# A change to a kernel

A Trainium2 kernel in raw Bass. Each change is traced through the code before it is run; then its result is given, and at the end why.

## The inputs

From the reference program:

~~~python
D_MODEL = 1024
BATCH = 1
SEQ = 256
DEPTH = 2
GRID_W = 64
N_HEADS = 16
HEAD_DIM = D_MODEL // N_HEADS
MAX_WIN_ROWS = 8
WIN_COLS = 16
COL_QBLOCK = 16
COL_BAND = COL_QBLOCK + WIN_COLS
NEG_INF = -1e30
CONV_WIDTH = 3
PEER_HEADS = 8
PEER_N_KEYS = 128
PEER_N_EXPERTS = PEER_N_KEYS * PEER_N_KEYS
PEER_TOPK = 16
PEER_KEY_DIM = 256
PEER_HALF_DIM = PEER_KEY_DIM // 2
PEER_TOK_CHUNK = 128
N_MIXERS = 2
RMS_EPS = 1e-6
HEAD_DIM_2 = 64
ROPE_THETA = 10000.0
NORM_EPS = 1e-6
Q_BLOCK = 128
NEG_INF_2 = -1e30
FORCE_SELECT = 1e9
NSA_HEADS = 8
NSA_KV_GROUPS = 2
NSA_HEADS_PER_GROUP = NSA_HEADS // NSA_KV_GROUPS
NSA_CMP_LEN = 32
NSA_CMP_STRIDE = 16
NSA_SEL_LEN = 64
NSA_SEL_TOPK = 16
NSA_WINDOW = 512
NSA_BRANCHES = 3
MOBA_HEADS = 8
MOBA_BLOCK = 256
MOBA_TOPK = 3
MEM_LEN = 256
MEM_HEADS = 4
RET_HEADS = 4
RET_QK_DIM = D_MODEL // RET_HEADS
RET_V_DIM = 2 * D_MODEL // RET_HEADS
RET_CHUNK = 128
NSA_Q_W = NSA_HEADS * HEAD_DIM_2
NSA_KV_W = NSA_KV_GROUPS * HEAD_DIM_2
def setup_inputs(seed=0):
    out = dict(first_inputs(seed))
    for name, value in second_inputs(seed + 1).items():
        if name != "x":
            out[name + "_2"] = value
    return out
def setup_inputs(seed=0):
    import zlib
    import numpy as np
    out = dict(_drawn_inputs(seed))
    spreads = {}
    factors = {'norm_ffn': 4.047,
     'l0_norm_g_2': 8.0,
     'l0_nsa_gate_b_2': 8.0,
     'l0_cmp_pe_k_2': 8.0,
     'l0_cmp_pe_v_2': 3.538,
     'l1_norm_g_2': 2.773,
     'l1_w_mem_kv_2': 3.07,
     'mem_norm_g_2': 8.0,
     'final_norm_g_2': 2.791}
    for name, (base, spread) in spreads.items():
        noise = np.random.default_rng([zlib.crc32(name.encode()), seed]).standard_normal(out[name].shape)
        drawn = base * np.exp(spread * noise) if base else spread * noise
        out[name] = jnp.asarray(drawn.astype(out[name].dtype))
    for name, factor in factors.items():
        out[name] = (out[name] * factor).astype(out[name].dtype)
    return out
~~~

## The kernel

This version passes the check below. Parts that the changes do not touch are left out, as marked.

~~~python
import math
from contextlib import ExitStack
import numpy as np
import concourse.bass as bass
from concourse import mybir
F32 = mybir.dt.float32
F32R = mybir.dt.float32r
BF16 = mybir.dt.bfloat16
U32 = mybir.dt.uint32
I32 = mybir.dt.int32
ALU = mybir.AluOpType
ACT = mybir.ActivationFunctionType
AX = mybir.AxisListType.X
P = 128
SEQ, D = 256, 1024
TT = SEQ // P
KT = D // P
# ... lines 18 to 23 left out
PEER_HEADS, N_KEYS, TOPK = 8, 128, 16
HP = 2 * PEER_HEADS
# ... lines 26 to 50 left out
WO_TURN, CONV_TURN, EVEN_TURN, ROWS_AFTER, ROWS_EARLY, ROWS_CONV = 30, 6, 2, 7, 2, 3
ARENA = 32768
L_QT, L_KT, L_V, L_BIAS, L_OT, L_PT = 0, 2048, 4096, 6144, 16384, 20480
P_LOW = 16384
P_QT, P_SC, P_KEYS, P_TOP = P_LOW, P_LOW + 4096, P_LOW + 8192, P_LOW + 10240
# ... lines 56 to 66 left out
UNIT = 1024
UKT = 2
RAW, SPLIT = 4, 2
# ... lines 70 to 101 left out
        self.at = {}
        self.bank, self.turn, self.own = [], [], []
        self.filled, self.told = [0] * 8, [0] * 8
        self.next = {ring: 0 for ring in self.RINGS}
    def add(self, name, count=1, own=True, ring="all"):
        for _ in range(count):
            b = self.RINGS[ring][self.next[ring] % len(self.RINGS[ring])]
            self.next[ring] += 1
            self.at.setdefault(name, []).append(len(self.bank))
            self.bank.append(b)
            self.turn.append(self.filled[b])
            self.filled[b] += 1
            self.told[b] += own
            self.own.append(self.told[b] if own else None)
    def of(self, name, k=0):
        return self.at[name][k]
# ... lines 118 to 146 left out
def even_pairs(n, lag=0):
    return [p for p, at in enumerate(EV_AT) if at + lag == n]
ODD_PLAN = {
    (0, 0): [("turn", 2)],
# ... lines 151 to 158 left out
    (10, 0): [("silu", 0), ("z", 0)], (10, 2): [("zT", 1), ("zT", 2)], (10, 3): [("z_low", 1), ("z_low", 2)],
    (11, 0): [("silu", 1), ("z", 1)], (11, 2): [("zT", 3), ("zT", 4)], (11, 3): [("z_low", 3), ("z_low", 4)],
    (12, 0): [("silu", 2), ("z", 2)], (12, 2): [("zT", 5), ("zT", 6)], (12, 3): [("z_low", 5), ("z_low", 6), ("silu", 3)],
    (13, 0): [("z", 3), ("ahead", 3), ("z_low", 7), ("z_low", 8)],
}
ODD_YT = (8, 0, 1, 2, 3, 4, 5, 6, 7)
ODD_LATE = {2: (7, 8)}
# ... lines 166 to 171 stand in the diff
NA_SCALED = 1
NA_JOINED = (20, 22, 24, 27)
NA = [(kind, a) for n in range(QKV_UNITS + 8) for kind, at in (("S", NA_S), ("T", NA_T))
      for a in range(NA_HEADS) if at[a] == n]
def na_steps(n):
    return [k for k, (kind, a) in enumerate(NA) if {"S": NA_S, "T": NA_T}[kind][a] == n]
# ... lines 178 to 181 left out
for _p, _n in enumerate(EV_AT):
    EVEN_PLAN.setdefault((_n // 4, _n % 4), []).insert(0, ("ev", _p))
for _s, _steps in enumerate(OM_STEPS):
    ODD_PLAN.setdefault((5 + (_s + 1) // 4, (_s + 1) % 4), []).extend(_steps)
def build(nc, d, out):
    ctx = ExitStack()
    with ctx:
# ... lines 189 to 196 left out
        def place(name, shape, dt=F32, at=None):
            size = math.prod(shape[1:]) * (2 if dt == BF16 else 4)
            if at is None:
                at = place_at[0]
                place_at[0] += (size + 63) // 64 * 64
            place_of[name] = at
            return nc.alloc_sbuf_tensor_at(name, list(shape), dt, offset=at)
        place_of = {}
        resid = place("resid", [P, TT, D])
        x_both = place("x_both", [P, 2, KT, SEQ], F32R)
        xh, xl = x_both[:, 0], x_both[:, 1]
        raw = place("raw", [P, RAW, UNIT])
        wh, wl = place("wh", [P, SPLIT, UNIT], F32R), place("wl", [P, SPLIT, UNIT], F32R)
        arena = place("arena", [P, ARENA])
        aux = place("aux", [P, 7456])
        ident = place("ident", [P, P])
        gains = place("gains", [P, len(NORMS), KT])
        small = place("small", [P, 64])
        convw = place("convw", [P, KT, 3])
        pos_i = place("pos_i", [P, TT], I32)
        gate_b = place("gate_b", [P, 24])
        pe_k = place("pe_k", [P, CMP_LEN])
        pe_v = place("pe_v", [P, CMP_LEN])
        w2k = place("w2k", [P, 2, HEAD])
        w2v = place("w2v", [P, HEAD])
        ret_stats = place("ret_stats", [P, RET_HEADS * TT, 2])
        bn = place("bn", [P, TT, 6])
        assert place_at[0] <= nc.sbuf_usable_end, (place_at[0], nc.sbuf_usable_end)
        def parts(name, words, tiles):
# ... lines 226 to 232 stand in the diff
        ev_out = parts("ev_out", E_YT, EVEN_OUT // P)
        od_out = [place(f"od_out_{p}", [P, ODD_OUT // P, SEQ], F32R, place_of["arena"] + 4 * words)
                  for p, words in zip("hl", (O_YT, O_YT_LOW))]
        x_in = [xh, xl]
        tail_w = [place(f"tail_w{p}", [P, SPLIT, UNIT], F32R, place_of["arena"] + 4 * (L_TAIL + k * SPLIT * UNIT))
                  for k, p in enumerate("hl")]
        tail_g = [place(f"tail_g{p}", [P, SPLIT, SEQ], F32R, place_of["arena"] + 4 * (L_TAIL + 2 * SPLIT * UNIT + k * SPLIT * SEQ))
                  for k, p in enumerate("hl")]
        warm = place("warm", [P, 512], BF16, place_of["arena"] + 4 * L_PT)
        at = place_of["aux"]
        lanes = place("lanes", [P, N_KEYS], BF16, at)
        at += 2 * N_KEYS
        weight_high = place("weight_high", [P, SEQ], F32, at)
        at += 4 * SEQ
        key_pairs = place("key_pairs", [P, SEQ, 2, 2], BF16, at)
        at += 2 * 4 * SEQ
        rest_pairs = place("rest_pairs", [P, 2, SEQ, 2], BF16, at)
        at += 2 * 4 * SEQ
        onehot = place("onehot", [P, RING, QUAD, 2, N_KEYS], BF16, at)
        at += 2 * RING * QUAD * 2 * N_KEYS
        first = place("first", [P, FIRSTS, 3, QUAD, N_KEYS], BF16, at)
        at += 2 * FIRSTS * 3 * QUAD * N_KEYS
        late = place("late", [P, 2, SEQ], F32, at)
# ... lines 256 to 260 left out
        def view(off, *shape):
            n = math.prod(shape)
            names = "abcd"[:len(shape)]
            v = arena[:, off:off + n]
            if len(shape) == 1:
                return v
            return v.rearrange(f"p ({' '.join(names)}) -> p {' '.join(names)}",
                               **{c: s for c, s in zip(names[1:], shape[1:])})
# ... lines 269 to 276 left out
        J = Jobs()
        units = []
        first_unit, chunk_end = {}, {}
        def weight(name, w, cols, order=None, chunks=None, rows=None):
            first_unit[name], chunk_end[name] = len(units), []
            for c0, n in chunks or [(c * CHUNK, min(CHUNK, cols - c * CHUNK)) for c in order or range(-(-cols // CHUNK))]:
                for k0 in (g * UKT * P for g in rows or range(w.shape[0] // (UKT * P))):
                    units.append((w[k0:k0 + UKT * P, c0:c0 + n].rearrange("(k p) n -> p k n", p=P), UKT, n))
                chunk_end[name].append(len(units))
        def weight_in(name, w, order):
            first_unit[name] = len(units)
            for c, u in order:
                units.append((w[u * UKT * P:(u + 1) * UKT * P, c * CHUNK:(c + 1) * CHUNK].rearrange("(k p) n -> p k n", p=P),
# ... lines 290 to 295 stand in the diff
            first_unit[f"down{layer}"] = len(units)
# ... lines 297 to 307 stand in the diff
        weight("even_in", d["l0_w_in_2"], EVEN_W, chunks=EVEN_COLS)
        weight("even_out", d["l0_w_out_2"], D, rows=EVEN_YT)
        weight("odd_in", d["l1_w_in_2"], ODD_W, ODD_CHUNKS)
        weight("odd_out", d["l1_w_out_2"], D, rows=ODD_YT)
        SEC = [("nsa_s", NSA_HEADS), ("nsa_w", NSA_HEADS), ("moba", MOBA_HEADS), ("mem_e", MEM_HEADS)]
        J.add("norm_attn", 2, ring="other")
        for n in range(QKV_UNITS + 8):
            if n < QKV_UNITS and n % 4 == 0:
                J.add("qkv", 2, own=False, ring="projection")
                J.add("norm_attn", 2 * (n == 0), ring="other")
            elif n == QKV_UNITS:
                J.add("wo", 4, own=False, ring="projection")
            J.add("na", len(na_steps(n)), ring="other")
            J.add("na_oT", NA_JOINED.count(n), ring="other")
# ... lines 322 to 332 stand in the diff
        J.add("norm_conv", 2, ring="projection"); J.add("conv_in", 2, own=False, ring="projection")
        J.add("norm_conv", 2, ring="projection"); J.add("rows_conv", ring="other")
        J.next["projection"] += 2
        J.add("conv_in", 10, own=False, ring="projection")
        J.add("conv_out", 4, own=False, ring="other"); J.add("norm_peer1", 2, ring="projection")
        J.next["projection"] += 2
        query_jobs(1, "other")
        J.add("norm_mem", 4, ring="projection"); J.add("mem0", 2, own=False, ring="projection")
        J.add("norm_even", 4, ring="other"); J.add("mem1", 2, own=False, ring="projection")
        def add_jobs(name, chunks, plan):
            for c in range(chunks + 1):
                if c < chunks:
                    J.add(name, 2, own=False, ring="projection")
                for u in range(KT // UKT):
                    if name == "even_in":
                        J.add("evO", len(even_pairs(4 * c + u, EV_O)), ring="other")
                        J.add("evT", 2 * len(even_pairs(4 * c + u, EV_T)), ring="other")
                    for kind, k in plan.get((c, u), ()):
                        if kind == "ev":
                            J.add("evS", 2, ring="other")
                        elif kind in ("omS", "omT", "omO"):
                            J.add(kind, 1 + (kind != "omO"), ring="other")
# ... lines 355 to 373 left out
        unit_of = {}
# ... lines 375 to 377 left out
        def bank(j):
            return banks[J.bank[j]]
# ... lines 380 to 392 left out
        read = [sem(f"bank{b}_read") for b in range(8)]
        def wait_filled(eng, j):
            if j in unit_of:
                eng.wait_ge(units_used, unit_of[j])
            else:
                eng.wait_ge(filled[J.bank[j]], J.own[j])
        def wait_read(eng, j):
            eng.wait_ge(read[J.bank[j]], J.turn[j] + 1)
# ... lines 401 to 413 left out
        hi_ready, lo_ready = sem("unit_high_ready"), sem("unit_low_ready")
        units_used = sem("units_used")
        x_whole, x_high, x_low = sem("x_whole"), sem("x_high"), sem("x_low")
# ... lines 417 to 458 left out
        def split_groups():
            order, n = {}, 0
# ... lines 461 to 466 left out
        XG = split_groups()
# ... lines 468 to 495 left out
        rows, rows_squared = aux_view(6144, SEQ), aux_view(6400, SEQ)
        x_tmp = aux_view(0, 4, 4 * P)
# ... lines 498 to 587 left out
        def _(sp):
# ... lines 589 to 592 left out
            def load(n):
                src, kts, cols = units[n]
                if n >= RAW:
                    sp.wait_ge(lo_ready, n - RAW + 1)
# ... lines 597 to 599 left out
            for kk, done in enumerate((first_landed, landed[0])):
                sp.dma_start(raw[:, 0, kk * CHUNK:(kk + 1) * CHUNK], units[0][0][:, kk, :]).then_inc(done, 16)
            load_x(1)
            n = 1
            while n < len(units):
# ... lines 605 to 609 left out
                for name in ("w_upT", "w_down"):
                    with sp.Fori(0, N_KEYS // RAW) as i:
                        for k in range(RAW):
                            sp.wait_ge(lo_ready, unit_wait(n + k - RAW + 1, i))
# ... lines 614 to 624 left out
        def _(pool):
# ... lines 626 to 659 left out
            for g in range(4):
                pool.wait_ge(units_used, 1 + 5 * g)
                pool.dma_start(na_bias[:, 4 * g:4 * g + 4], d["na_bias"][:, 4 * g:4 * g + 4])\
                    .then_inc(extra_loaded[f"bias{g}"], 16)
            def dump(name):
                if DEBUG:
                    pool.wait_ge(residual_ready, 4 * RES[name])
                    pool.dma_start(d["dbg"][RES[name] - 1], resid[:]).then_inc(sem("dbg"), 16)
            for layer, done in enumerate(("wo", "conv")):
# ... lines 669 to 674 stand in the diff
                    pool.wait_ge(up_copied, unit_wait(joined(layer, t) + 1, i))
                    pool.tensor_tensor(acts[:, bass.ds(i * 4 + t, 1), :].rearrange("p a b -> p (a b)"), halves[:, 0], halves[:, 1], ALU.add)\
                        .then_inc(up_summed, 1)
                for c0, c1 in SPANS:
                    if together(c0):
                        with pool.Fori(0, (c1 - c0) // 4) as i:
                            for t in range(c0, c0 + 4):
# ... lines 682 to 685 left out
                if layer == 1:
# ... lines 687 to 691 left out
                    pool.wait_ge(units_used, first_unit["down1"] + HALF)
# ... lines 693 to 726 left out
        def _(pe):
            at = [0]
            def take(name, k):
                j = J.of(name, k)
                assert j == at[0], (name, k, j, at[0])
                at[0] += 1
                if J.turn[j]:
                    pe.wait_ge(read[J.bank[j]], J.turn[j])
                return j
            def done(ins, j):
                ins.then_inc(filled[J.bank[j]], 1)
            unit = [0]
            def split_ready(name, n):
                pe.wait_ge(x_low, XG[name] + n)
            def norm(name, src=resid):
                for g in range(4):
                    j = take(f"norm_{name}", g)
                    t, k0 = g % 2, (g // 2) * 4
                    if g < 2:
                        pe.wait_ge(scale_ready, 2 * SCALES.index(name) + t + 1)
# ... lines 747 to 750 left out
            def turn(name, after, groups):
                for g in groups:
                    j = take(f"norm_{name}", g)
                    t, k0 = g % 2, (g // 2) * 4
                    if after:
                        pe.wait_ge(residual_ready, 4 * (RES[after] - 1) + g + 1)
                    elif g == 0:
                        pe.wait_ge(ident_loaded, 16)
                    if not after:
                        pe.wait_ge(x_loaded[g], 16)
                    for k in range(4):
                        last = pe.transpose(bank(j)[:, k * P:(k + 1) * P], resid[:, t, (k0 + k) * P:(k0 + k + 1) * P], ident[:])
                    done(last, j)
            def turn_rows(job, name):
                j = take(job, 0)
                pe.wait_ge(row_scale, ROW_SCALES.index(name) + 1)
                for t in range(TT):
                    last = pe.transpose(bank(j)[:, t * P:(t + 1) * P], token[:, t:t + 1].to_broadcast([P, P]), ident[:])
                done(last, j)
            def norm_parts(name):
                return lambda k0: split_ready(f"norm_{name}", 2 if k0 < 4 else 4)
            def project(name, forms, lhs, tiles=KT, k=0, after=lambda u: None, ready=None, by_bank=False, middle=lambda u: None):
                for form in forms:
                    js = [take(name, k), take(name, k + 1)]
                    k += 2
                    for k0 in range(0, tiles, UKT):
# ... lines 777 to 781 left out
                        if by_bank and k0 + LAST * UKT == tiles:
                            for b in range(2):
                                for i in range(LAST):
                                    w = [t[:, 0:UKT * cols].rearrange("p (k n) -> p k n", k=UKT) for t in unit_parts(n + i)]
                                    for part, xp in ((0, 0), (0, 1), (1, 0)):
                                        if b == 0 and xp == 0:
                                            pe.wait_ge((hi_ready, lo_ready)[part], n + i + 1)
                                        for kk in range(UKT):
                                            kt = k0 + i * UKT + kk
                                            last = pe.matmul(bank(js[b])[:, 0:cols], lhsT=lhs[xp][:, kt, b * P:(b + 1) * P],
                                                             rhs=w[part][:, kk, :], start=False, stop=part == 1 and kt == tiles - 1,
                                                             skip_group_check=True)
                                    if b == 1:
                                        last.then_inc(units_used, 1)
# ... lines 796 to 799 left out
                        for part in range(2):
                            if part:
                                middle(k0 // UKT)
                            if n or part:
                                pe.wait_ge((hi_ready, lo_ready)[part], n + 1)
                            for kk in range(UKT):
                                kt = k0 + kk
                                if n == 0 and part == 0:
                                    pe.wait_ge((first_weights, hi_ready)[kk], 1)
                                for xp in range(2 - part):
# ... lines 810 to 812 left out
                                    for b in range(2):
# ... lines 814 to 822 left out
                                        else:
                                            for m in range(2):
                                                f = dict(flags, start=flags["start"] and m == 0)
                                                last = pe.matmul(bank(js[b])[:, m * 256:(m + 1) * 256],
                                                                 lhsT=x[:, kt, m * P:(m + 1) * P],
                                                                 rhs=w[part][:, kk, 256:512], **f)
                        last.then_inc(units_used, 1)
                        unit[0] += 1
                        after(k0 // UKT)
            def project_in(name, lhs, order, after, ready):
                js = [take(name, k) for k in range(4)]
                tiles = max(u for c, u in order) * UKT + UKT
                for i, (c, u) in enumerate(order):
                    n = unit[0]
                    ready(u * UKT)
                    w = [t[:, n % SPLIT, :].rearrange("p (k n) -> p k n", k=UKT) for t in (wh, wl)]
                    for part in range(2):
                        pe.wait_ge((hi_ready, lo_ready)[part], n + 1)
                        for kk in range(UKT):
                            kt = u * UKT + kk
                            for xp in range(2 - part):
                                for b in range(2):
                                    last = pe.matmul(bank(js[2 * c + b])[:, :], lhsT=lhs[xp][:, kt, b * P:(b + 1) * P],
                                                     rhs=w[part][:, kk, :], start=kt == 0 and part == 0 and xp == 0,
                                                     stop=kt == tiles - 1 and part == 1, skip_group_check=True)
# ... lines 848 to 853 stand in the diff
                _, _, qT, kT, v = na_heads[a]
                if kind == "S":
                    for t in range(TT):
                        last = pe.matmul(bank(j)[:, t * SEQ:(t + 1) * SEQ], lhsT=qT[:, t * P:(t + 1) * P], rhs=kT, start=True, stop=True)
                else:
                    pe.wait_ge(na_weights, a // 2 + 1)
                    for q, (kt, t) in enumerate(weight_tiles("na")):
                        last = pe.transpose(bank(j)[:, q * P:(q + 1) * P], scores_of("na", a)[:, t, kt * P:(kt + 1) * P], ident[:])
                done(last, j)
            def na_outputs(g):
                for a in range(4 * g, 4 * g + 4):
                    wait_read(pe, J.of("na", NA.index(("T", a))))
                for i in range(2):
                    wait_read(pe, J.of("qkv", 2 * (4 + g // 2) + i))
                j = take("na_oT", g)
                for i in range(2):
                    for kt in range(TT):
                        for side in range(2):
                            a = 4 * g + 2 * i + side
                            last = pe.matmul(bank(j)[side * HEAD:(side + 1) * HEAD, i * SEQ:(i + 1) * SEQ], lhsT=na_heads[a][4][kt],
                                             rhs=turned_of("na", a)[:, TT * kt:TT * kt + TT, :].rearrange("p t q -> p (t q)"),
                                             start=kt == 0, stop=kt == TT - 1, skip_group_check=True)
                done(last, j)
            def pair_scores(name, p):
                for i in range(2):
                    j = take(name + "S", 2 * p + i)
                    family, _, qT, kT, v = pair_heads[name][2 * p + i]
                    for t in range(TT):
                        keys = key_tiles(family, t) * P
                        last = pe.matmul(bank(j)[:, t * SEQ:t * SEQ + keys], lhsT=qT[:, t * P:(t + 1) * P],
                                         rhs=kT[:, 0:keys], start=True, stop=True)
                    done(last, j)
            def pair_turned(name, p):
                for i in range(2):
                    n = head_base[name] + 2 * p + i
                    j = take(name + "T", 2 * p + i)
                    pe.wait_ge(weights_ready, n + 1)
                    for q, (kt, t) in enumerate(weight_tiles(pair_heads[name][2 * p][0])):
# ... lines 892 to 894 left out
            def pair_outputs(name, p):
                j = take(name + "O", p)
                for i in range(2):
                    wait_read(pe, turned_at(name, p, i))
                    family, _, qT, kT, v = pair_heads[name][2 * p + i]
                    for t in range(TT):
                        n = key_tiles(family, t)
                        for kt in range(n):
                            last = pe.matmul(bank(j)[:, (i * TT + t) * HEAD:(i * TT + t + 1) * HEAD],
                                             lhsT=turned_of(name, head_base[name] + 2 * p + i)[:, weight_tiles(family).index((kt, t)), :],
# ... lines 905 to 931 stand in the diff
                def up(t, i=0):
                    n, b = u0 + t, t % 2
                    w = [x[:, n % SPLIT, :].rearrange("p (k e) -> p k e", k=KT) for x in (wh, wl)]
                    if t >= 2 and together(t - 2):
                        pe.wait_ge(up_copied, unit_wait(joined(layer, t - 1), i))
                    elif t >= 2:
                        pe.wait_ge(gelu_done, unit_wait(N_KEYS * layer + t - 1, i))
                    if together(t):
                        pe.wait_ge(hi_ready, unit_wait(n + 1, i))
                        for k in range(KT):
                            pe.matmul(banks[b].rearrange("p (a b) -> p a b", a=2), lhsT=w[0][:, k, :], rhs=x_both[:, :, k, :],
                                      start=k == 0, stop=False, skip_group_check=True)
                        pe.wait_ge(lo_ready, unit_wait(n + 1, i))
                        for k in range(KT):
                            last = pe.matmul(banks[b][:, 0:SEQ], lhsT=w[1][:, k, :], rhs=xh[:, k, :], start=False, stop=k == KT - 1,
                                             skip_group_check=True)
                        last.then_inc(units_used, 1)
                        return
                    for part in range(2):
                        pe.wait_ge((hi_ready, lo_ready)[part], unit_wait(n + 1, i))
                        for k in range(KT):
# ... lines 953 to 955 left out
                    last.then_inc(units_used, 1)
                def down(t, i=0, start=False, stop=False):
                    n = d0 + t
                    g = [x[:, t % SPLIT, :] for x in (gh, gl)]
                    for part in range(2):
                        pe.wait_ge((hi_ready, lo_ready)[part], unit_wait(n + 1, i))
# ... lines 962 to 970 left out
                    last.then_inc(units_used, 1)
# ... lines 972 to 1024 left out
                for h, tiles in enumerate((TAIL, TAIL_SECOND)):
                    for t in tiles:
                        g = gated_parts(layer, t)
                        for part, w in enumerate(unit_parts(d0 + t)):
                            if h == 0:
                                pe.wait_ge((hi_ready, lo_ready)[part], d0 + t + 1)
# ... lines 1031 to 1036 left out
                        if h == 1:
                            last.then_inc(units_used, 1)
# ... lines 1039 to 1043 left out
            def even_steps(c, u):
                for kind, k in EVEN_PLAN.get((c, u), ()):
# ... lines 1046 to 1078 left out
                    elif kind == "cmp_S" and k == 0:
                        js = [take("cmp_S", a) for a in range(2)]
# ... lines 1081 to 1243 left out
            for c in range(2):
                project("even_out", "N", ev_out, EVEN_OUT // P, k=2 * c, ready=lambda k0: split_ready("even_yT", k0 // 2 + 1),
                        after=out_unit)
# ... lines 1247 to 1251 left out
            for c in range(2):
                project("odd_out", "N", od_out, ODD_OUT // P, k=2 * c, ready=lambda k0: split_ready("odd_yT", k0 // 2 + 1),
                        after=odd_out_unit, by_bank=c == 1)
            assert at[0] == len(J.bank)
        @block.scalar
        def _(act):
# ... lines 1258 to 1260 left out
            def evac(dst, j, src=None, func=ACT.Copy, scale=1.0):
                wait_filled(act, j)
                act.activation(dst, bank(j)[:, :] if src is None else src, func, scale=scale).then_inc(read[J.bank[j]], 1)
                wait_read(act, j)
            issued = [0]
            def high(n, i=0):
                kts, cols = (1, UNIT) if units[n] is None else units[n][1:]
                act.wait_ge(landed[n % RAW], i * 16 + 16 * (n // RAW + 1))
                if n in free_after:
                    act.wait_ge(units_used, free_after[n])
                elif n >= SPLIT and n not in kept and n not in ending:
                    act.wait_ge(units_used, unit_wait(n - SPLIT + 1, i))
                act.activation(unit_parts(n)[0][:, 0:kts * cols], raw[:, n % RAW, 0:kts * cols], ACT.Copy)\
                    .then_inc(hi_ready, 1)
            def highs(end, ahead=SPLIT):
                while issued[0] < min(end + ahead, len(units)):
                    high(issued[0])
                    issued[0] += 1
            def split_x(name, dst, count_=4, whole=None, some=None):
                for g in range(count_) if some is None else some:
                    n = XG[name] + g
                    if whole is None:
                        j = J.of(name, g)
                        wait_filled(act, j)
                        act.activation(dst[0][:, 2 * g:2 * g + 2, :].rearrange("p a b -> p (a b)"), bank(j)[:, :],
                                       ACT.Copy).then_inc(x_high, 1)
                    else:
                        act.wait_ge(x_whole, whole(g)[0])
                        act.activation(whole(g)[1], whole(g)[2], ACT.Copy).then_inc(x_high, 1)
            def norm_split(name, dst=x_in, some=None):
                t0 = SPLITS.index(name) * 4
                def whole(g):
                    t, k0 = g % 2, (g // 2) * 4
                    return (t0 + g + 1, dst[0][:, k0:k0 + 4, t * P:(t + 1) * P],
                            x_tmp[:, g].rearrange("p (k q) -> p k q", k=4))
                split_x(name if name.startswith("rescaled") else f"norm_{name}", dst, whole=whole, some=some)
            def squared_part(after, p):
                c, t = p // 2, p % 2
                if after:
                    act.wait_ge(residual_ready, 4 * (RES[after] - 1) + p + 1)
# ... lines 1301 to 1320 left out
            def na_step(k):
                kind, a = NA[k]
                if kind == "T":
                    evac(turned_of("na", a).rearrange("p a b -> p (a b)"), J.of("na", k))
# ... lines 1325 to 1336 left out
                        row = scores_of(name, n)[:, t, 0:key_tiles(family, t) * P]
                        ins = act.activation(row, row, ACT.Exp, bias=pair_top[:, n % 4, t:t + 1],
                                             accum_out=sums_of(name, n)[:, t:t + 1])
                    ins.then_inc(weights_ready, 1)
            def pair_turned(name, p):
                for i in range(2):
                    w = len(weight_tiles(pair_heads[name][2 * p][0])) * P
# ... lines 1344 to 1359 stand in the diff
                    t, q = k // 4, k % 4
                    evac(sc[:, t, 4 * q:4 * q + 4, :].rearrange("p a b -> p (a b)"), J.of(f"scores{layer}", k),
                         scale=token[:, t:t + 1])
                u0, d0 = first_unit[f"up{layer}"], first_unit[f"down{layer}"]
                assert issued[0] == u0 + SPLIT
                def gelu(t, i=0):
                    act.wait_ge(units_used, unit_wait(u0 + t + 1, i))
                    dst = acts[:, bass.ds(i * 4 + t, 1), :].rearrange("p a b -> p (a b)")
                    act.activation(dst, banks[t % 2][:, 0:SEQ], ACT.Gelu).then_inc(gelu_done, 1)
                def copy_halves(t, i=0):
                    act.wait_ge(units_used, unit_wait(u0 + t + 1, i))
# ... lines 1371 to 1377 left out
                def two(t, i=0):
                    for k in (t, t + 1):
                        copy_halves(k, i)
                        high(u0 + k + SPLIT, i)
# ... lines 1382 to 1410 left out
                def late_gelu(t):
                    n = QUAD * quads_before(t)
                    act.wait_ge(units_used, u0 + t + 1)
# ... lines 1414 to 1435 left out
                def gated_high(t, i=0):
                    if d0 + t in free_after:
                        act.wait_ge(units_used, free_after[d0 + t])
                    elif (t >= SPLIT or not isinstance(i, int)) and d0 + t not in kept:
                        act.wait_ge(units_used, unit_wait(d0 + t - SPLIT + 1, i))
# ... lines 1441 to 1543 left out
            def first_weights_high(kk, done):
                act.wait_ge((first_landed, landed[0])[kk], 16)
                act.activation(wh[:, 0, kk * CHUNK:(kk + 1) * CHUNK], raw[:, 0, kk * CHUNK:(kk + 1) * CHUNK], ACT.Copy).then_inc(done, 1)
# ... lines 1547 to 1560 left out
            for n in range(QKV_UNITS + 8):
                highs(first_unit["qkv"] + n + 1)
                c = n // 4
                if n % 4 == 3 and c in (4, 5):
                    act.wait_ge(row_scale, ROW_SCALES.index("attn") + 1)
# ... lines 1566 to 1576 left out
            conv = first_unit["conv_in"]
# ... lines 1578 to 1587 left out
            for h in range(2):
# ... lines 1589 to 1593 left out
                for g in range(2 * h, 2 * h + 2):
                    act.wait_ge(conv_ready, g + 1)
                    act.activation(conv_out[0][:, 2 * g:2 * g + 2], view(C_Y, KT, SEQ)[:, 2 * g:2 * g + 2], ACT.Copy)\
                        .then_inc(x_high, 1)
# ... lines 1598 to 1621 left out
            for c in range(len(EVEN_COLS) + 1):
                for u in range(KT // UKT):
                    if c < len(EVEN_COLS):
# ... lines 1625 to 1627 left out
                        if u == KT // UKT - 1:
                            c0, n = EVEN_COLS[c]
                            if c == 0:
                                act.wait_ge(row_scale, ROW_SCALES.index("even") + 1)
# ... lines 1632 to 1637 left out
            for c, cols in enumerate(ODD_CHUNKS):
                for u in range(KT // UKT):
                    highs(first_unit["odd_in"] + KT // UKT * c + u + 1)
                    if u == KT // UKT - 1:
                        if c == 0:
                            act.wait_ge(row_scale, ROW_SCALES.index("odd") + 1)
# ... lines 1644 to 1651 left out
            for t in range(TT):
                squared_part("odd", 2 + t)
                act.wait_ge(row_scale, ROW_SCALES.index("final") + 1 + t)
# ... lines 1655 to 1660 left out
        def _(dve):
# ... lines 1662 to 1667 left out
            def read_out(ins, j):
                ins.then_inc(read[J.bank[j]], 1)
# ... lines 1670 to 1672 left out
            def low(n, i=0):
                kts, cols = (1, UNIT) if units[n] is None else units[n][1:]
                dve.wait_ge(hi_ready, unit_wait(n + 1, i))
                hi, lo = unit_parts(n)
                tt(lo[:, 0:kts * cols], raw[:, n % RAW, 0:kts * cols], hi[:, 0:kts * cols].bitcast(F32), ALU.subtract)\
                    .then_inc(lo_ready, 1)
            def lows(end, ahead=SPLIT):
                while issued[0] < min(end + ahead, len(units)):
                    low(issued[0])
                    issued[0] += 1
            def split_low(name, dst, count_, some=None):
                for g in range(count_) if some is None else some:
                    n, j = XG[name] + g, J.of(name, g)
                    dve.wait_ge(x_high, n + 1)
# ... lines 1687 to 1690 left out
            def row_scales(name):
                dve.wait_ge(row_scale, ROW_SCALES.index(name) + 1)
# ... lines 1693 to 1699 left out
            def whole(name, g):
                j = J.of(f"norm_{name}", g)
                k0 = (g // 2) * 4
# ... lines 1703 to 1707 left out
            def lower(name, g, dst):
                t, k0 = g % 2, (g // 2) * 4
                x0 = XG[name if name.startswith("rescaled") else f"norm_{name}"]
                dve.wait_ge(x_high, x0 + g + 1)
                tell(tt(dst[1][:, k0:k0 + 4, t * P:(t + 1) * P], turned(g),
                        dst[0][:, k0:k0 + 4, t * P:(t + 1) * P].bitcast(F32), ALU.subtract), x_low, x0 + g + 1)
            def rescale(layer, g):
                t, j = g % 2, J.of(f"rows{layer}")
                wait_filled(dve, j)
                rows = bank(j)[:, t * P:(t + 1) * P].unsqueeze(1).to_broadcast([P, 4, P])
# ... lines 1718 to 1752 left out
            def na_scores(steps):
                for a in steps:
                    j = J.of("na", NA.index(("S", a)))
                    wait_filled(dve, j)
                    read_out(stt(scores_of("na", a), bank(j)[:, :].rearrange("p (t k) -> p t k", t=TT), 1.0, na_bias[:, a], ALU.mult, ALU.add), j)
                for a in steps:
                    tell(dve.tensor_reduce(small[:, 8 + (a % 4) * 2:10 + (a % 4) * 2], scores_of("na", a), AX, ALU.max, negate=True),
                         scores_shifted, a + 1)
            def na_scale(p):
                a = 2 * p
                dve.wait_ge(weights_ready, a + 2)
                step(dve.reciprocal(pair_scale, na_sums[:, a:a + 2]))
                weights = na_s[:, a % 6:a % 6 + 2]
# ... lines 1766 to 1780 stand in the diff
                def advance():
                    low(u0 + tile[0])
                    tile[0] += 1
                    spent[0] = 0
                    for t in range(TT):
                        if tile[0] == SUM_TILES[t]:
# ... lines 1787 to 1827 left out
                def after(m):
                    dve.wait_ge(dve_step, m)
# ... lines 1830 to 1874 left out
                for t in range(TT):
# ... lines 1876 to 1909 left out
                    for i in range(2):
# ... lines 1911 to 1913 left out
                        for h0 in range(0, PEER_HEADS, PEER_HEADS // 2):
                            some = by_head[:, h0:h0 + PEER_HEADS // 2]
# ... lines 1916 to 1954 left out
                def gated_low(t, i=0):
# ... lines 1956 to 1958 left out
                    tt(lo, src, hi.bitcast(F32), ALU.subtract).then_inc(g_low, 1)
# ... lines 1960 to 2021 left out
                def add_down(c, t):
                    if c == 0:
                        dve.wait_ge(half_done, layer + 1)
                    else:
                        dve.wait_ge(units_used, d0 + N_KEYS)
# ... lines 2027 to 2079 left out
            for n in range(QKV_UNITS + 8):
# ... lines 2081 to 2093 left out
                if n % 4 == 3 and c < 4:
                    by_token = rows.unsqueeze(1).to_broadcast([P, 2, SEQ])
                    for k in range(2):
                        j, i = J.of("qkv", 2 * c + k), 4 * (c // 2) + 2 * k
                        wait_filled(dve, j)
                        pair = bank(j)[:, :].rearrange("p (a b) -> p a b", a=2)
# ... lines 2100 to 2111 left out
            conv = first_unit["conv_in"]
# ... lines 2113 to 2115 left out
            for h in range(2):
                for k in range(2):
                    lows(conv + 12 * h + 4 + k)
                    wait_read(dve, J.of("conv_in", 6 * h + k))
                    pair = cT[:, 4 * h + 2 * k:4 * h + 2 * k + 2, :]
# ... lines 2121 to 2134 left out
                for k in range(2):
                    g, j = 2 * h + k, J.of("conv_in", 6 * h + 4 + k)
                    pair = y[:, 2 * g:2 * g + 2]
# ... lines 2138 to 2140 left out
                for g in range(2 * h, 2 * h + 2):
                    n = XG["conv"] + g + 1
                    dve.wait_ge(x_high, n)
# ... lines 2144 to 2195 left out
            def even_steps(c, u):
                for kind, k in EVEN_PLAN.get((c, u), ()):
# ... lines 2198 to 2215 left out
                    elif kind == "cmp_blocks":
                        j, kv, pe_sb = J.of("even_T", k), "vk"[k], (pe_v, pe_k)[k]
                        wait_filled(dve, j)
                        for r in range(2):
                            rows = slice(r * HEAD, (r + 1) * HEAD)
# ... lines 2221 to 2296 left out
            def pair_scores(name, p):
                slots = pair_of(ev_s, p)
                for i in range(2):
# ... lines 2300 to 2309 left out
                    ins.then_inc(read[J.bank[j]], 1)
# ... lines 2311 to 2353 left out
            def odd_steps(c, u):
                for kind, k in ODD_PLAN.get((c, u), ()):
# ... lines 2356 to 2375 left out
                    elif kind == "ret_O":
                        js = [J.of("ret_O", TT * k + t) for t in range(TT)]
                        for t in range(TT):
                            wait_filled(dve, js[t])
# ... lines 2380 to 2423 left out
            def sum_squares(t):
                dve.wait_ge(squared, 4 * ROW_SCALES.index("final") + 3 + t)
                stt(small[:, 4 + t:5 + t], small[:, 2 * t:2 * t + 1], D * EPS, small[:, 2 * t + 1:2 * t + 2], ALU.add, ALU.add)\
                    .then_inc(final_summed, 1)
            def scaled(t):
                dve.wait_ge(row_scale, ROW_SCALES.index("final") + 1 + t)
# ... lines 2430 to 2503 left out
~~~

## The check

Each version is built for the chip and then run in the instruction-level simulator with its race detector on. The run must end, and the outputs must be finite and agree with the reference within bounds. A version can fail by a data race, a semaphore race, a deadlock, NaN or inf, wrong values, a read of memory that it has not written, or a refusal by the build. The simulator fills memory that was never written with NaN and refuses most reads of bytes that still belong to an earlier tile.

## Change 1, to the kernel above

~~~diff
--- before.py
+++ after.py
@@ -166,6 +166,7 @@
 CONV_CHUNKS = (2, 4, 0, 3, 5, 1)
 QKV_CHUNKS = (0, 2, 1, 3, 4, 5)
 WO_ORDER = ((0, 0), (1, 0), (0, 1), (1, 1), (0, 2), (0, 3), (1, 2), (1, 3))
+QUERY_ORDER = ((0, 0), (1, 0), (0, 1), (1, 1)) + tuple((c, h) for c in range(2, 8) for h in range(2))
 QKV_UNITS = 24
 NA_S = tuple(9 + a // 2 * 2 for a in range(NA_HEADS))
 NA_T = tuple(NA_S[a] + 2 + a % 2 for a in range(NA_HEADS))
@@ -226,7 +227,8 @@
             size = tiles * SEQ
             return [place(f"{name}_{p}", [P, tiles, SEQ], F32R, place_of["arena"] + 4 * (words + k * size))
                     for k, p in enumerate("hl")]
-        x_raw = parts("x_raw", 0, KT)
+        x_raw_both = place("x_raw_both", [P, 2, KT, SEQ], F32R, place_of["arena"])
+        x_raw = [x_raw_both[:, 0], x_raw_both[:, 1]]
         na_out = parts("na_out", L_OT, KT)
         conv_out = parts("conv_out", C_YT, KT)
         mem_in_T = parts("mem_in", E_T, KT)
@@ -290,6 +292,11 @@
                               UKT, CHUNK))
             chunk_end[name] = [first_unit[name] + max(i for i, (c, u) in enumerate(order) if c == chunk) + 1
                                for chunk in range(2)]
+        def weight_joined(name, w, order):
+            first_unit[name] = len(units)
+            for c, h in order:
+                units.append((w[h * 4 * P:(h + 1) * 4 * P, c * SEQ:(c + 1) * SEQ].rearrange("(k p) n -> p k n", p=P), 4, SEQ))
+            chunk_end[name] = [first_unit[name] + order.index((c, 1)) + 1 for c in range(8)]
         def experts(layer):
             first_unit[f"up{layer}"] = len(units)
             units.extend([None] * N_KEYS)
@@ -297,11 +304,11 @@
             units.extend([None] * N_KEYS)
         weight("qkv", d["attn_w_qkv"], 3 * D, QKV_CHUNKS)
         weight_in("wo", d["attn_w_o"], WO_ORDER)
-        weight("query0", d["peer_w_query"][0], 2048)
+        weight_joined("query0", d["peer_w_query"][0], QUERY_ORDER)
         experts(0)
         weight("conv_in", d["conv_w_in"], 3 * D, CONV_CHUNKS)
         weight_in("conv_out", d["conv_w_out"], WO_ORDER)
-        weight("query1", d["peer_w_query"][1], 2048)
+        weight_joined("query1", d["peer_w_query"][1], QUERY_ORDER)
         experts(1)
         weight("mem0", d["l0_w_mem_kv_2"], 512)
         weight("mem1", d["l1_w_mem_kv_2"], 512)
@@ -322,11 +329,11 @@
             J.add("rows_attn", n == ROWS_EARLY, ring="other")
             J.add("norm_peer0", 2 * (n == WO_TURN), ring="other")
         def query_jobs(layer, ring):
-            for k in range(4):
-                J.add(f"query{layer}", 2, own=False, ring="projection")
-                if k == 0:
+            for i, (c, h) in enumerate(QUERY_ORDER):
+                J.add(f"query{layer}", 2 * (h == 0), own=False, ring="projection")
+                if i == 0:
                     J.add(f"norm_peer{layer}", 2, ring=ring)
-                elif k == ROWS_AFTER // 4:
+                elif i == ROWS_AFTER:
                     J.add(f"rows{layer}", ring="other")
             J.add(f"scores{layer}", 8, ring="other"); J.add(f"idxT{layer}", 2, ring="other")
         query_jobs(0, "other")
@@ -669,6 +676,11 @@
                 row_scales(f"peer{layer}")
                 pool.dma_start(view(P_KEYS, HP, N_KEYS), d["keysT"][layer])\
                     .then_inc(extra_loaded["keys"], 16)
+                for g in range(4):
+                    t, k0 = g % 2, (g // 2) * 4
+                    pool.wait_ge(x_high, XG[f"rescaled{layer}"] + g + 1)
+                    pool.tensor_tensor(xl[:, k0:k0 + 4, t * P:(t + 1) * P], x_tmp[:, g].rearrange("p (k q) -> p k q", k=4),
+                                       xh[:, k0:k0 + 4, t * P:(t + 1) * P].bitcast(F32), ALU.subtract).then_inc(x_low, 1)
                 pool.wait_ge(x_low, XG[f"rescaled{layer}"] + 4)
                 pool.dma_start(lanes[:], d["c_lanes"].partition_broadcast(P)).then_inc(extra_loaded["lanes"], 16)
                 def sum_halves(t, i=0):
@@ -848,6 +860,28 @@
                     last.then_inc(units_used, 1)
                     unit[0] += 1
                     after(i)
+            def project_joined(name, x, order, after, ready):
+                js = {}
+                for i, (c, h) in enumerate(order):
+                    n = unit[0]
+                    if h == 0:
+                        js[c] = [take(name, 2 * c), take(name, 2 * c + 1)]
+                    ready(4 * h)
+                    w = [t[:, n % SPLIT, :].rearrange("p (k n) -> p k n", k=4) for t in (wh, wl)]
+                    for part in range(2):
+                        pe.wait_ge((hi_ready, lo_ready)[part], n + 1)
+                        for k in range(4):
+                            for m in range(2):
+                                to = bank(js[c][m])
+                                if part == 0:
+                                    pe.matmul(to.rearrange("p (a b) -> p a b", a=2), lhsT=w[0][:, k, m * P:(m + 1) * P],
+                                              rhs=x[:, :, 4 * h + k, :], start=h == 0 and k == 0, stop=False, skip_group_check=True)
+                                else:
+                                    last = pe.matmul(to[:, 0:SEQ], lhsT=w[1][:, k, m * P:(m + 1) * P], rhs=x[:, 0, 4 * h + k, :],
+                                                     start=False, stop=h == 1 and k == 3, skip_group_check=True)
+                    last.then_inc(units_used, 1)
+                    unit[0] += 1
+                    after(i)
             def na_step(k):
                 kind, a = NA[k]
                 j = take("na", k)
@@ -905,27 +939,26 @@
                                              rhs=v[kt], start=(kt == 0), stop=(kt == n - 1))
                 done(last, j)
             def peer(layer):
-                for c in range(4):
-                    def after(u):
-                        if 4 * c + u == 0:
-                            turn(f"peer{layer}", ("wo", "conv")[layer], (2, 3))
-                        elif 4 * c + u == ROWS_AFTER:
-                            turn_rows(f"rows{layer}", f"peer{layer}")
-                    project(f"query{layer}", "T", x_raw, k=2 * c, after=after, ready=norm_parts(f"peer{layer}"))
+                def after(i):
+                    if i == 0:
+                        turn(f"peer{layer}", ("wo", "conv")[layer], (2, 3))
+                    elif i == ROWS_AFTER:
+                        turn_rows(f"rows{layer}", f"peer{layer}")
+                project_joined(f"query{layer}", x_raw_both, QUERY_ORDER, after, norm_parts(f"peer{layer}"))
                 qT = view(P_QT, HP, SEQ)
                 keys = view(P_KEYS, HP, N_KEYS)
                 pe.wait_ge(extra_loaded["keys"], 16 * (layer + 1))
                 for k in range(8):
                     t, q = k // 4, k % 4
                     j = take(f"scores{layer}", k)
-                    for i in range(2):
-                        wait_read(pe, J.of(f"query{layer}", 2 * q + i))
+                    for i in range(4):
+                        wait_read(pe, J.of(f"query{layer}", 4 * q + i))
                     for i in range(4):
                         last = pe.matmul(bank(j)[:, i * P:(i + 1) * P], lhsT=qT[:, 4 * q + i, t * P:(t + 1) * P],
                                          rhs=keys[:, 4 * q + i, :], start=True, stop=True)
                     done(last, j)
                 u0, d0 = first_unit[f"up{layer}"], first_unit[f"down{layer}"]
-                for k in range(4, 8):
+                for k in range(12, 16):
                     wait_read(pe, J.of(f"query{layer}", k))
                 split_ready(f"rescaled{layer}", 4)
                 q0 = QUADS * layer
@@ -1344,16 +1377,13 @@
                     j = turned_at(name, p, i)
                     evac(turned_of(name, head_base[name] + 2 * p + i).rearrange("p a b -> p (a b)")[:, 0:w], j, bank(j)[:, 0:w])
             def peer(layer):
-                qT = view(P_QT, HP, SEQ)
                 query = first_unit[f"query{layer}"]
-                for k in range(8):
-                    if k == 4:
-                        norm_split(f"rescaled{layer}", some=(0, 1))
-                        for ahead in (2, 3, 4):
-                            highs(query + ROWS_AFTER + ahead)
-                        norm_split(f"rescaled{layer}", some=(2, 3))
-                    highs(unit_of[J.of(f"query{layer}", k)])
-                    evac(qT[:, 2 * k:2 * k + 2, :].rearrange("p a b -> p (a b)"), J.of(f"query{layer}", k))
+                highs(query + ROWS_AFTER + 1)
+                norm_split(f"rescaled{layer}", some=(0, 1))
+                for ahead in (2, 3, 4):
+                    highs(query + ROWS_AFTER + ahead)
+                norm_split(f"rescaled{layer}", some=(2, 3))
+                highs(first_unit[f"up{layer}"])
                 sc = view(P_SC, TT, HP, N_KEYS)
                 act.wait_ge(row_scale, ROW_SCALES.index(f"peer{layer}") + 1)
                 for k in range(8):
@@ -1766,15 +1796,25 @@
                 tell(tt(weights, weights, pair_scale.unsqueeze(3).to_broadcast([P, 2, TT, SEQ]), ALU.mult), na_weights, p + 1)
             def peer(layer):
                 u0, d0 = first_unit[f"up{layer}"], first_unit[f"down{layer}"]
-                at = first_unit[f"query{layer}"] + ROWS_AFTER + 1
-                lows(at)
+                qT, query = view(P_QT, HP, SEQ), first_unit[f"query{layer}"]
+                summed_to = [0]
+                def queries(end):
+                    for n in range(summed_to[0] + 1, end + 1):
+                        if query + n in chunk_end[f"query{layer}"]:
+                            c = chunk_end[f"query{layer}"].index(query + n)
+                            for k in (2 * c, 2 * c + 1):
+                                j = J.of(f"query{layer}", k)
+                                wait_filled(dve, j)
+                                dve.tensor_reduce(qT[:, k, :], bank(j)[:, :].rearrange("p (a b) -> p b a", a=2), AX, ALU.add).then_inc(read[J.bank[j]], 1)
+                        lows(query + n)
+                    summed_to[0] = end
+                queries(ROWS_AFTER + 1)
                 for pair in ((0, 1), (2, 3)):
                     for g in pair:
                         rescale(layer, g)
-                    lows(at + 1 + pair[0])
-                    for g in pair:
-                        lower(f"rescaled{layer}", g, x_in)
-                    lows(at + 2 + pair[0])
+                    queries(ROWS_AFTER + 2 + pair[0])
+                    queries(ROWS_AFTER + 3 + pair[0])
+                queries(len(QUERY_ORDER))
                 lows(u0)
                 sc = view(P_SC, TT, HP, N_KEYS)
                 spent, tile, turned_to = [0], [SPLIT], [0]
~~~

### Trace

1. Hunks in order.
- `QUERY_ORDER`: 16 pairs (c, h).
- `x_raw_both` [P,2,8,256] F32R at arena word 0 replaces two `parts`.
- `weight_joined`: units [P,4,256]; `chunk_end` has 8 entries; used for query0 and query1.
- `query_jobs`: 16 jobs per layer on ring "projection"; `rows` job at i == 7.
- Pool: four subtracts writing `xl`, waiting `x_high`, incrementing `x_low`.
- PE: `project_joined`; `wait_read` indices become 4q+i and 12..15.
- ACT: `qT` evacuation removed, only `highs` and `norm_split` remain.
- DVE: `queries` reduces banks into `qT`; the `lower` calls for `rescaled` are removed.

2. Layout. The old high part sat at word 0, the low part at word 2048 (8×256). `x_raw_both[:, 1]` starts at word 2048, so the bytes are the same and end at 4096, below `P_QT` = 16384. `norm_split` and `lower` write through `x_raw`, now slices of the tensor that PE reads. A unit is 4×256 = 1024 = `UNIT` words; the count stays 16 (before: 4 chunks × 4 units of 2×512), so `first_unit` of `up` does not move.

3. Chunk ends, relative to `query`: `order.index((c,1)) + 1` gives c0→3, c1→4, c2→6, c3→8, … c7→16. Job 2c+m holds columns c·256+m·128, which is `qT[:, 2c+m]`. `unit_of` is filled in left-out lines, as is `RINGS`.

4. Job order. J: i=0 query×2, norm_peer×2; i=1 query×2; i=4, 6 query×2; i=7 rows; i=8..14 even, query×2. PE: `take` at h == 0, `after(0)` takes norm groups 2, 3, `after(7)` takes rows. The sequences match, so the `assert` in `take` holds. Sixteen jobs instead of eight shift the ring by 8; the qkv, wo and `js` uses indicate a ring of 4, for which the phase is kept.

5. Matmuls. Part 0 writes [128, 2, 256] = 512 fp32, one bank; `rhs=x[:, :, 4*h+k, :]` steps 2048 elements inside the partition, F32R in SBUF like `lhsT`. `start` is set only at h=0, k=0, and that matmul covers the whole bank and all four quadrants. Each m has its own job and bank, so no second start clears an open group. Columns 0:256 collect wh·xh + wl·xh, columns 256:512 wh·xl; the DVE reduce over `a` adds the halves, with one PSUM input and fp32 output.

6. Bank reuse with a ring of 4: c0 and c1 hold four banks; c2 at unit 4 waits `read` for c0. DVE `queries`: n=1 `lows(query+1)` issues lows to query+2; n=3 waits fill (`units_used` ≥ query+3, needing low query+2, issued), reduces, then issues low query+4. n=4 needs low query+3, issued at n=2. At n=16 the fill needs low query+15, issued at n=14. ACT's high n waits `units_used` ≥ n−1, which these supply.

7. Rescale chain. `queries(8)` ends with c3 reduced and lows through query+9. `rescale(0)` waits the rows job, taken after unit 7. ACT `highs(query+8)` issues through query+9, then `norm_split` (0,1) waits `x_whole`. DVE pair (0,1) runs `queries(9)`, `queries(10)`: low query+10 needs high query+10, issued after `norm_split`, which needs only rescale 0, 1, already issued. Pair (2,3): rescale 2, 3 precede low query+12; ACT highs reach query+13 before `norm_split` (2,3), and high query+13 needs `units_used` ≥ query+12, low query+11, issued in `queries(10)`. No cycle. ACT `highs(u0)` leaves `issued` at u0+2, satisfying its assert.

8. Pool data. Group g waits `x_high` ≥ XG+g+1, so `xh` is written; ACT waited `x_whole` first, so `x_tmp` is written too. All operands are SBUF, starting at partition 0, each core on its own partitions. The four writes to `xl` cover disjoint (k0, t) blocks. The old contents of `xl` are overwritten as late as the DVE `lower` did, behind the same `x_high` wait. The `lanes` DMA overwrites aux words 0.., which are `x_tmp`, after `x_low` ≥ XG+4; see step 9 for whose increments those are.

9. `x_low` now has two incrementing engines. Can a wait be met by the wrong one? Before the Pool increments: norm groups 2, 3 were lowered on DVE before PE's unit 2 (`ready(4)` waits XG[norm]+4), and unit 7 → rows → rescale → ACT → Pool follows. The norm increments are therefore ordered before Pool's. After: the next DVE increment belongs to a later stage, behind PE's `split_ready(rescaled, 4)`. The total stays four. Waits on the rescaled range ask only for XG+4, the full count, so the order among the Pool increments does not matter. The removed `lower` used `tell(..., x_low, x0+g+1)`; its body is left out, and whether it keeps a running count is not visible.

10. Waits removed with DVE `lower`. It gave DVE a wait on `x_high` up to XG+4, ordering ACT's and its own reads of `x_tmp` (aux words 0..2047) before later DVE work. DVE's selection stage may write aux (`weight_high`, `key_pairs` start at byte 256). Does anything order Pool's read of `x_tmp` before such writes? ACT's reads: `norm_split` (2,3) precedes the score evacuations on ACT's queue, and each `evac` ends in `wait_read`. Pool's reads: DVE has no printed wait on `x_low`. The PE chain: `idxT` jobs are taken after `split_ready(rescaled, 4)`, since the eight score takes precede that line and `idxT` follows them in J. DVE writes that come after an `idxT` fill are thus behind Pool. `weight_high` is [P, SEQ] and `key_pairs` [P, SEQ, 2, 2], token in the free dimension, the transposed layout that `idxT` yields. `advance` issues low(u0+2), which needs high u0+2, `units_used` ≥ u0+1, again behind `split_ready`. The lines that first write aux in selection (1787–1954) are left out.

11. Waits removed with ACT `evac`. `qT` writes now come from DVE with `then_inc(read)`; PE waits `wait_read` on jobs 4q..4q+3 before reading `qT[:, 4q+i]`: q=0 jobs 0–3, q=3 jobs 12–15. In layer 0, the last earlier users of arena words 16384..20479 (`L_OT`, the `wo` operand) were PE reads before unit query+3, which `wait_filled` covers; DVE's own low writes there precede PE's use by `x_low`. `read[b]` gets DVE increments, each separated from the previous tenant's by PE's `take` wait. Jobs 12–15 are the last four ring users, as 4–7 were, guarding the banks `up` reuses.

12. Pool order: the subtracts follow `row_scales` and the keys DMA, so neither the rows job nor the scores wait behind them. The same-engine neighbours write disjoint bytes. `lows(u0)` after `queries(16)` issues nothing.

13. Weighing. No certain fault is found: job order, flags, counts and wait chains close. The riskiest new access is Pool's read of `x_tmp` against DVE's later aux writes; PE's `split_ready(f"rescaled{layer}", 4)` ahead of `idxT` and `up` closes it for the visible paths, with some selection lines unseen. A data race there is the possible failure, then a semaphore complaint on `x_low`. The forecast is a pass.

Verdict before the run: it passes the check (chance of passing: 66 in 100).

### Result

The version passed the check. It also gave the right result on a Trainium2 chip.

## Why change 1 passed

A near version read memory that it had not written, or went out of bounds:

~~~text
RuntimeError: Attempt to read data for sbuf tensor x_raw_both_70 (id: 27) accessed memory that's potentially conflicting with
  - x_raw_h_68 (line 204, 
~~~

From that version to this one:

~~~diff
--- before.py
+++ after.py
@@ -228,6 +228,6 @@
             return [place(f"{name}_{p}", [P, tiles, SEQ], F32R, place_of["arena"] + 4 * (words + k * size))
                     for k, p in enumerate("hl")]
-        x_raw = parts("x_raw", 0, KT)
         x_raw_both = place("x_raw_both", [P, 2, KT, SEQ], F32R, place_of["arena"])
+        x_raw = [x_raw_both[:, 0], x_raw_both[:, 1]]
         na_out = parts("na_out", L_OT, KT)
         conv_out = parts("conv_out", C_YT, KT)
~~~

The weakest place is the tensor under which the query input is written and read. `project_joined` reads high and low parts in one operand, `rhs=x[:, :, 4 * h + k, :]`, with `x` = `x_raw_both`, [P, 2, 8, 256] at arena word 0. The line `x_raw = [x_raw_both[:, 0], x_raw_both[:, 1]]` makes whatever writes through `x_raw` write that same tensor: words 0..2047 high, 2048..4095 low. The calls that pass `x_raw` to the writers are left out.

The near version kept `x_raw = parts("x_raw", 0, KT)`, which places `x_raw_h` and `x_raw_l` over the same 4096 words as separate tensors. The writers filled those, and PE read through `x_raw_both`, under which nothing had been written. The message names this pair: a read of `x_raw_both_70` conflicting with `x_raw_h_68`. The rule comes from the check and the message: most reads of bytes that still belong to another tensor are refused, this one among them. The addresses coincide, so the near version would likely have read the right bytes on a chip (not run).

The accumulation holds because `start=h == 0 and k == 0` falls on one matmul per bank, covering all 512 columns; the Trainium skill ("PSUM — Partial Sum Buffer") states that such a matmul clears the written-bits of its whole bank, and no second group is open there.

The trace in hindsight. Step 2 decided it: the writers go through `x_raw`, now slices of the tensor PE reads. One count in step 7 is false: before `norm_split` (2,3) the last call is `highs(query + 11)`, which issues through query+12, not query+13, and high query+12 needs `units_used` ≥ query+11, hence low query+10, issued in `queries(9)`. The absence of a cycle is not affected. In step 10, byte 256 of aux is the start of `weight_high` alone; `key_pairs` starts at byte 1280. The chunk ends (3, 4, 6, 8, … 16) and the `lows` and `highs` counts of step 6 recount correctly.

Steps 4 and 6 guessed a ring of 4, step 2 assumed the unseen calls that pass `x_raw`, step 9 lacked the body of `tell`, and step 10 the selection lines. The pass settles these for the check: no deadlock, no semaphore race on `x_low`, no race on `x_tmp`. Step 13 ranked Pool's `x_tmp` read as riskiest and did not name a mismatch of tensor names as a way to fail.

To carry over. When a change adds a tensor placed over the bytes of existing ones so that an operand can span them, check that every writer writes through the new tensor or its slices. For most reads, equal addresses under another name do not satisfy the simulator.
